# A change to a kernel

A Trainium2 kernel in raw Bass. Each change is traced through the code before it is run; then its result is given, and at the end why.

## The inputs

From the reference program:

~~~python
D_MODEL = 1024
BATCH = 1
SEQ = 512
DEPTH = 2
GRID_W = 64
CTX_LEN = 256
HEAD_DIM = 64
D_CONV = 512
CONV_K = 31
NA_HEADS = 8
NA_MAX_ROWS = 8
NA_COLS = 16
WA_HEADS = 8
WA_KV_HEADS = 2
WA_WINDOW = 128
WA_BLOCK = 128
ROPE_BASE = 10000.0
EPS = 1e-6
D_NA = NA_HEADS * HEAD_DIM
D_WA = WA_HEADS * HEAD_DIM
D_WA_KV = WA_KV_HEADS * HEAD_DIM
SPLIT_SIZES = (2 * D_CONV, D_CONV, D_NA, D_NA, D_NA, D_NA, D_WA, D_WA_KV, D_WA_KV, D_WA, 3 * D_MODEL)
D_IN = sum(SPLIT_SIZES)
SPLIT_POINTS = tuple(int(v) for v in np.cumsum(SPLIT_SIZES)[:-1])
SPLIT_STARTS = (0,) + SPLIT_POINTS
N_MIXERS = 2
LRU_WIDTH = 1280
LRU_BLOCKS = 10
LRU_BLOCK_W = LRU_WIDTH // LRU_BLOCKS
LRU_CONV = 4
LRU_C = 8.0
N_HEADS = 16
N_KV = 4
GROUP = N_HEADS // N_KV
N_BRANCH = 3
CMP_BLOCK = 32
CMP_STRIDE = 16
CMP_HIDDEN = 256
SEL_BLOCK = 64
N_SELECT = 8
WINDOW = 512
Q_BLOCK = 64
FORCED_BONUS = 1e4
NEG = -1e30
Q_COLS = N_HEADS * HEAD_DIM
KV_COLS = 2 * N_KV * HEAD_DIM
D_FF = 3072
FFN_CONV = 3
def setup_inputs(seed=0):
    out = dict(first_inputs(seed))
    for name, value in second_inputs(seed + 1).items():
        if name != "x":
            out[name + "_2"] = value
    return out
def setup_inputs(seed=0):
    import zlib
    import numpy as np
    out = dict(_drawn_inputs(seed))
    spreads = {}
    factors = {'norm_g': 8.0,
     'b_ada': 3.615,
     'conv_b': 8.0,
     'cln_g': 8.0,
     'cln_b': 8.0,
     'na_q_norm': 8.0,
     'na_k_norm': 8.0,
     'na_rpb': 8.0,
     'wa_q_norm': 8.0,
     'wa_k_norm': 8.0,
     'wa_sink': 8.0,
     'lru_gate_b_2': 180.096,
     'nsa_cmp_b1_2': 64.0,
     'ffn_conv_b_2': 30.648,
     'lru_norm_g_2': 64.0,
     'lru_conv_b_2': 64.0,
     'lru_gate_w_2': 47.424,
     'lru_a_param_2': 62.04,
     'nsa_norm_g_2': 8.0,
     'nsa_w_in_2': 3.337,
     'nsa_cmp_pos_2': 8.0,
     'nsa_cmp_w1_2': 5.437,
     'nsa_cmp_w2_2': 4.496,
     'nsa_w_out_2': 3.132,
     'ffn_norm_g_2': 8.0,
     'lru_w_in_2': 8.0,
     'lru_conv_w_2': 8.0,
     'lru_w_out_2': 8.0}
    for name, (base, spread) in spreads.items():
        noise = np.random.default_rng([zlib.crc32(name.encode()), seed]).standard_normal(out[name].shape)
        drawn = base * np.exp(spread * noise) if base else spread * noise
        out[name] = jnp.asarray(drawn.astype(out[name].dtype))
    for name, factor in factors.items():
        out[name] = (out[name] * factor).astype(out[name].dtype)
    return out
~~~

## The kernel

This version passes the check below. Parts that the changes do not touch are left out, as marked.

~~~python
import itertools
import math
from contextlib import ExitStack
import numpy as np
import concourse.bass as bass
from concourse import mybir
F32 = mybir.dt.float32
F32R = mybir.dt.float32r
ALU = mybir.AluOpType
ACT = mybir.ActivationFunctionType
AX = mybir.AxisListType
S = 512
# ... lines 13 to 17 left out
NRAW = 3
NSPL = 3
# ... lines 20 to 34 left out
SM_N = _n
# ... lines 36 to 49 left out
        self.count, self.latest, self.at, self.seen = {}, {}, {}, {}
# ... lines 51 to 57 left out
    def did(self, name, *keys, by=1):
        n = self.count[name] = self.count.get(name, 0) + by
        self.latest[name.split("_")[0]] = (name, n)
        for k in keys:
            self.at.setdefault(k, []).append((name, n))
        return self.sem(name), by
# ... lines 64 to 66 left out
    def due(self, who, *keys):
        need, seen = {}, self.seen.setdefault(who, {})
        for k in listed(keys):
            for name, n in (self.known[k] if self.known is not None else ()):
                if n > seen.get(name, 0):
                    need[name] = seen[name] = n
        return [(self.sem(name), n) for name, n in sorted(need.items())]
# ... lines 74 to 77 left out
        self.slot, self.after = {}, {}
    def take(self, name):
        i = self.idle.pop(0)
        self.slot[name], self.after[name] = i, self.free[i]
    def release(self, name, *keys):
        i = self.slot[name]
        assert i not in self.idle
        self.idle.append(i)
        self.free[i] = list(keys)
    def of(self, name):
        return self.slots[self.slot[name]]
# ... lines 89 to 98 left out
        self.banks, self.free, self.held, self.after = banks, free, {}, {}
    def take(self, name, which):
        self.held[name] = which
        self.after[name] = listed([self.free[i] for i in which])
        for i in which:
            self.free[i] = None
    def release(self, name, *keys):
        for i in self.held[name]:
            self.free[i] = list(keys)
    def of(self, name):
        return self.banks[self.held[name][0]]
class Inert:
    def then_inc(self, sem, by): return self
    def wait_ge(self, sem, n): return self
    def matmul(self, *a, **k): return self
    def transpose(self, *a, **k): return self
    def activation(self, *a, **k): return self
    def preload_act_table_set(self, *a): return self
    def tensor_copy(self, *a, **k): return self
    def tensor_tensor(self, *a, **k): return self
# ... lines 119 to 133 left out
R768 = [(0, 512, 0), (512, 256, 512)]
# ... lines 135 to 196 left out
class Plan:
    def __init__(self, PS, STAT, T, U):
        self.pairs, self.stat = Ring(PS), Ring(STAT)
        self.tmp = self.T_ring = Ring(T)
        self.W, self.wj, self.parts = [], {}, {}
        self.steps, self.sub = {}, {}
        self.orders, self.banks, self.pts = {}, {}, {}
        self.begin()
        for L in range(2):
            self.mix(L)
        self.tmp = Ring(U)
# ... lines 208 to 211 left out
    def chunk(self, name, part, args):
        self.wj[name, part] = len(self.W)
        self.W.append(args)
    def linear(self, name, parts):
        self.pairs.take(name)
        self.parts[name] = parts
        for i, (args, _) in enumerate(parts):
            self.chunk(name, i, args)
# ... lines 220 to 234 left out
    def rms(self, sq):
        for k in range(8):
            self.tmp.take(("h", sq, k))
            if k:
                self.tmp.release(("h", sq, k - 1), ("hl", sq, k - 1))
        self.tmp.release(("h", sq, 7), ("hl", sq, 7))
    def mod_end(self, c):
        halves = (("row", c, 0), ("row", c, 1))[:1 if c >= 0 else 2]
        for x in halves:
            self.tmp.take(x)
        self.pairs.release(("mod", c), ("row", c))
        self.pairs.take(("modt", c))
        for x in halves:
            self.tmp.release(x, ("modt", c))
        self.pairs.release(("modt", c), ("modv", c))
# ... lines 250 to 256 stand in the diff
        for i in range(6):
            self.pairs.take(("x", i))
            self.pairs.release(("x", i), ("x", i))
        self.pairs.take("roots0")
# ... lines 261 to 264 left out
    def border(self):
        self.win(("cb", 1, 0), 1, 512)
        self.win(("ca", 1, 0), 1, 0)
        for k in range(8):
            self.tick(3, k)
# ... lines 270 to 273 left out
    def win(self, name, L, col):
        self.linear(name, [((f"w_in{L}", col // 128, 0, 1024, 1), list(range(8)))])
    def mix(self, L):
# ... lines 277 to 282 left out
        for m in range(8):
            nm = ("wo", L, m)
            self.linear(nm, [((f"w_o{L}", m, 0, 1024, 1), list(range(8)))])
# ... lines 286 to 304 left out
    def branch(self, L, br):
# ... lines 306 to 380 left out
        for ph in range(5):
# ... lines 382 to 391 left out
            steps, at = [], {k: list(v) for k, v in late.items()}
            for kind, m, col in chunks:
                for k, v in chain(kind, m).items():
                    at.setdefault(len(steps) + k, []).extend(v)
                steps += lin(kind, m, col)
            n = len(steps)
# ... lines 398 to 407 left out
                    at.setdefault(1 if f else 18, []).extend(to)
            made, late = woven(steps, at, 0, n, heads(ph - 1))
            order += tapped(made, 3 if L == 0 else 5, ph > 0) + ([("gate", L, br, ph - 1, f) for f in range(2)] if ph else [])
        assert not late
# ... lines 412 to 420 stand in the diff
        def merge(m):
            return lin("mg", m, cm) + [("mgev", ("mg", L, br, m))]
        def proj(m):
            nm = ("pj", L, br, m)
# ... lines 425 to 437 left out
        for m in range(4):
            steps, at = lin("cg", m, 1024), (3, 5, 2, 2)[m]
            order += beside(steps[0:at] + conv[m] + steps[at:] + [("cgev", ("cg", L, br, m))])
# ... lines 441 to 447 left out
        return order + (tick(30) + tick(31) + [("modend", L, 2)] if L == 0 else [])
    def attn(self, L, br):
# ... lines 450 to 453 left out
        p2, p3 = lent.slots
        B = self.banks[L, br] = Banks([p2[:, 0:512], p2[:, 512:1024], p3[:, 0:512], p3[:, 512:1024]],
                                      [lent.free[0], lent.free[0], lent.free[1], lent.free[1]])
        pt = self.pts[L, br] = Ring([0, 1])
        turn, tmp, pairs = 0, self.tmp, self.pairs
        for u in order:
            kind, nm = u[0], u[1]
            if kind == "lin":
                if u[2] == 0:
                    woven = nm[0] in ("ak", "aq", "av", "ag") or nm[0] == "mg" and nm[3] < 3 + br
                    self.linear(nm, [((u[3], u[4], 0, 128 * u[5], POOLED if woven and L and br else 1), list(range(u[5])))])
# ... lines 465 to 620 left out
        self.bank, self.mbank = Ring(banks[0:5], free[0:5]), Ring(banks[5:8], free[5:8])
# ... lines 622 to 631 left out
        bank, tmp = self.bank, self.tmp
# ... lines 633 to 646 left out
        elif u[0] in ("vt", "gt"):
# ... lines 648 to 714 left out
        at = {(2, 4): [("const",)], (5, 3): [("gt", ("n", 20))], (5, 5): [("gl", 0)], (5, 7): [("gl", 1)], (6, 1): [("gl", 2)], (6, 3): [("gl", 3)],
              (12, 4): [("hid", 0)], (13, 0): [("c2", 0)], (13, 4): [("c2out", 0)], (16, 2): [("hid", 1)], (16, 6): [("c2", 1)], (17, 0): [("c2out", 1)]}
# ... lines 717 to 785 left out
def build(nc, t, out):
    ctx = ExitStack()
    def sb(name, shape, dt=F32, stack=ctx):
        return stack.enter_context(nc.sbuf_tensor(name, shape, dt))
    with ctx:
        X = sb("X", [128, 8, S])
        RAW = [sb(f"RAW{i}", [128, 1024]) for i in range(NRAW)]
        WH = [sb(f"WH{i}", [128, 1024], F32R) for i in range(NSPL)]
        WL = [sb(f"WL{i}", [128, 1024], F32R) for i in range(NSPL)]
        CO = sb("CO", [128, 512])
        MODS = [sb(f"MOD{i}", [128, 24, 2]) for i in range(2)]
        AB = sb("AB", [128, 8, 2])
        EPSC = sb("EPSC", [128, 1])
# ... lines 799 to 805 stand in the diff
        SMA = sb("SMA", [128, SM_1], F32, both)
        with ExitStack() as first:
            sb("gapx", [128, 16 * NT], F32, first)
            MW = [sb(f"MW{i}", [128, 512], F32, first) for i in range(NMOD)]
# ... lines 810 to 813 left out
        HH, HL, Y, CC, CSG, APD, CGH, CGL = ([None, None] for _ in range(8))
        OO, QA, QB, KA, KB, VV, QG, PT, AGH, AGL = ({} for _ in range(10))
        MKR, IDR, RC, ER, BS, BT = ([None, None] for _ in range(6))
        for L in range(2):
# ... lines 818 to 908 left out
        ident, ones, bones, rmat = (CO[:, 128 * i:128 * i + 128] for i in range(4))
        sems = ExitStack()
        E = Events(lambda name: sems.enter_context(nc.semaphore("s_" + name)))
        did, due, here = E.did, E.due, E.here
        P = Plan([PS[:, i, :] for i in range(4)], [STAT[:, i, :] for i in range(8)], T, U)
        pairs, stat = P.pairs, P.stat
        def smc(a, b):
            return SMA[:, a:b] if a < SM_1 else SM[:, a - SM_1:b - SM_1]
        def sm(name, a=0, n=None):
            o, w = SM_AT[name]
            return smc(o + a, o + a + (w - a if n is None else n))
        def xa(k, a0, n):
            return X[:, k, a0:a0 + n] if a0 < S else XC2[:, k, a0 - S:a0 - S + n]
        def buf(name):
            return (P.T_ring if name in P.T_ring.slot else P.tmp).of(name)
        def was(name):
            return (P.T_ring if name in P.T_ring.slot else P.tmp).after[name]
# ... lines 926 to 928 left out
        half = {j: i % NSPL for i, j in enumerate(rounded)}
        earlier = {j: ("wfree", rounded[i - NSPL]) if i >= NSPL else None for i, j in enumerate(rounded)}
        def sp_loads(sp, upto):
            while done["sync"] <= min(upto, len(P.W) - 1):
# ... lines 933 to 936 left out
                sp.dma_start(RAW[j % NRAW][:, 0:n], t[name][i, :, c0:c0 + n]).then_inc(*did(f"q_w{j % NRAW}", ("raw", j), by=16))
                done["sync"] += 1
        def act_split(act, upto):
            while done["act"] <= min(upto, len(P.W) - 1):
                j = done["act"]
                n, how = P.W[j][3:5]
                if how and how != POOLED:
                    for w in due("act", ("raw", j), earlier[j]):
                        act.wait_ge(*w)
                    act.activation(WH[half[j]][:, 0:n], RAW[j % NRAW][:, 0:n], ACT.Copy).then_inc(*did("act_whi", ("whi", j)))
                done["act"] += 1
        def dve_split(dve, upto):
            while done["dve"] <= min(upto, len(P.W) - 1):
                j = done["dve"]
                n, how = P.W[j][3:5]
                if how == 1:
                    for w in due("dve", ("whi", j)):
                        dve.wait_ge(*w)
                    dve.tensor_tensor(WL[half[j]][:, 0:n], RAW[j % NRAW][:, 0:n], WH[half[j]][:, 0:n].bitcast(F32), ALU.subtract).then_inc(*did("dve_wlo", ("wlo", j)))
                done["dve"] += 1
        def pool_split(pool, its):
            for j in its:
                n = P.W[j][3]
                for w in due("pool", ("whi", j)):
                    pool.wait_ge(*w)
                done["turn"] += 1
                pool.tensor_tensor(WL[half[j]][:, 0:n], RAW[j % NRAW][:, 0:n], WH[half[j]][:, 0:n].bitcast(F32), ALU.subtract).then_inc(*did("pool_wlo", ("wlo", j), ("turn", done["turn"])))
        def pool_weights(pool, upto):
            while done["pool"] <= min(upto, len(P.W) - 1):
                j = done["pool"]
                n, how = P.W[j][3:5]
                if how == POOLED:
                    for w in due("pool", ("raw", j), earlier[j], ("turn", done["turn"])):
                        pool.wait_ge(*w)
                    pool.tensor_copy(WH[half[j]][:, 0:n], RAW[j % NRAW][:, 0:n]).then_inc(*did("pool_whi", ("whi", j)))
                    pool_split(pool, [j])
                done["pool"] += 1
        def ahead(name, part=0):
            return P.wj[name, part] + NSPL - 1
        def pe_linear(pe, name, rhs, ranges, need, among=None):
# ... lines 977 to 979 left out
            for part, (_, ks) in enumerate(parts):
# ... lines 981 to 995 left out
                mm.then_inc(*did("pe_lin", ("wfree", j), ("lin", name) if part == len(parts) - 1 else ("linpart", name, part)))
# ... lines 997 to 1050 left out
        def dve_rms(dve, sq, hh, hl, need, scale_of, bias_of, split=None):
# ... lines 1052 to 1054 left out
            def low(k):
                h = buf(("h", sq, k))
                for q, (a0, n, c) in enumerate(ranges):
# ... lines 1058 to 1060 left out
                    if bi is None:
                        dve.tensor_tensor(lo, h[:, a0:a0 + n], hi, ALU.subtract).then_inc(*did("dve_h", ("hl", sq, k)))
                    else:
                        dve.scalar_tensor_tensor(lo, h[:, a0:a0 + n], bi, hi, ALU.add, ALU.subtract).then_inc(*did("dve_h", ("hl", sq, k)))
# ... lines 1065 to 1077 left out
        def act_rms(act, sq, hh, bias_of, split=None):
            for k in range(8):
# ... lines 1080 to 1082 left out
                for q, (a0, n, c) in enumerate(R768 if sq == "in" else R512):
                    for w in due("act", ("hx", sq, k, q), ("sh0", k // 2) if sq == "in" else None):
                        act.wait_ge(*w)
                    if bias_of(k, q) is None:
                        act.activation(hh[:, k, a0:a0 + n], h[:, a0:a0 + n], ACT.Copy).then_inc(*did("act_h", ("hh", sq, k, q)))
# ... lines 1088 to 1128 left out
        def dve_context_low(dve, k):
            for w in due("dve", ("hhc", k)):
                dve.wait_ge(*w)
            dve.scalar_tensor_tensor(HL[1][:, k, S:NT], context(k), MODS[1][:, k, 1:2], HH[1][:, k, S:NT].bitcast(F32), ALU.add, ALU.subtract).then_inc(*did("dve_h", ("hlc", k)))
# ... lines 1133 to 1148 left out
        def sp_begin(sp):
            sp.dma_start(SMA[:, :], t["sm"][:, 0:SM_1]).then_inc(*did("q_sm", ("sm",), by=16))
# ... lines 1151 to 1163 left out
        def pe_begin(pe):
# ... lines 1165 to 1169 left out
            for i in range(8, 32):
# ... lines 1171 to 1173 left out
                if i == 18:
# ... lines 1175 to 1177 left out
                    for a0, n, c in R768:
                        mm = pe.matmul(ps[:, c:c + n], ones, DG[:, a0:a0 + n], start=True, stop=True)
                    mm.then_inc(*did("pe_sq", ("roots",)))
        def pe_turn(pe, i):
# ... lines 1182 to 1184 left out
            for k in range(8):
                mm = pe.transpose(ps[:, 128 * k:128 * k + 128], XT[i][:, 128 * k:128 * k + 128], ident)
            mm.then_inc(*did("pe_x", ("xp", i)))
        def pe_piece(pe, i):
            c, k = divmod(i, 8)
            for w in due("pe", ("mw", i), ("cs",), ("row0", c - 2) if c >= 2 else pairs.after["mod0"]):
                pe.wait_ge(*w)
            pe.matmul(rows0(c)[0:2, :], CS[:, 2 * k:2 * k + 2], MW[i % NMOD][:, :], start=(k == 0), stop=(k == 7)).then_inc(*did("pe_mod", ("mm0", i)))
        def pe_turn0(pe, c):
            for w in due("pe", ("row0", c), ("co",), ("ab0", c - 2) if c >= 2 else pairs.after["modt0"]):
                pe.wait_ge(*w)
            for m in range(4):
                mm = pe.transpose(turned0(c)[:, 2 * m:2 * m + 2], ROW[0:2, c % 2, 128 * m:128 * m + 128], ident[0:2, 0:2])
            mm.then_inc(*did("pe_modt", ("turn0", c)))
        def act_row0(act, c):
            for w in due("act", ("mm0", 8 * c + 7), ("turn0", c - 2) if c >= 2 else None):
                act.wait_ge(*w)
            act.activation(ROW[0:2, c % 2, :], rows0(c)[0:2, :], ACT.Copy).then_inc(*did("act_row", ("row0", c)))
        def pe_mod_end(pe, c):
            ps = pairs.of(("modt", c))
            if ("modt", c) in KEEP_OWN:
                for w in due("pe", pairs.after["modt", c], ("co",)):
                    pe.wait_ge(*w)
                spare["part"] = ps[:, 768:1024]
                pe_keep(pe, KEEP_OWN["modt", c])
            for w in due("pe", ("row", c), pairs.after["modt", c], ("co",)):
# ... lines 1211 to 1227 stand in the diff
            dst = MODS[L][:, m0:m0 + n, :]
            key = ("mods",) if 0 <= c < 3 else None
# ... lines 1230 to 1242 stand in the diff
                act.dma_start(XT[i][:, :], src).then_inc(*did(f"q_xt{i}", ("xt", i), by=16))
# ... lines 1244 to 1252 stand in the diff
                    act.wait_ge(*w)
                act.activation(XQ[:, :], XT[i][:, :], ACT.Square, accum_out=NM[:, i:i + 1]).then_inc(*did("act_sq", ("xsum", i)))
            act_row0(act, 0)
            for w in due("act", ("root0", 0)):
# ... lines 1257 to 1263 left out
        def dve_begin(dve):
            for w in due("dve", ("sm",)):
                dve.wait_ge(*w)
            dve.tensor_scalar(B1, sm("b_ada0", 8, 8), 1.0, None, ALU.add).then_inc(*did("dve_mod", ("b1",)))
            for i in range(6):
                for w in due("dve", ("xp", i)):
# ... lines 1270 to 1278 stand in the diff
            dve_turn0(dve, 0)
            for w in due("dve", ("root0", 2)):
                dve.wait_ge(*w)
            dve.scalar_tensor_tensor(NM[:, 24:30], NM[:, 16:22], -0.5, NM[:, 16:22], ALU.mult, ALU.mult).then_inc(*did("dve_rs", ("root0", 3)))
            for w in due("dve", ("root0", 3)):
# ... lines 1284 to 1288 left out
            for i in range(6):
                for w in due("dve", ("root0", 5), ("co",)):
                    dve.wait_ge(*w)
                dve.tensor_scalar(DG[:, 128 * i:128 * i + 128], ident, NM[:, 16 + i:17 + i], None, ALU.mult).then_inc(*did("dve_rs", ("dg",)))
# ... lines 1293 to 1295 left out
        def dve_turn0(dve, c):
# ... lines 1297 to 1299 left out
            dve.tensor_tensor(MODS[0][:, 2 * c:2 * c + 2, :], ps[:, 0:4].rearrange("p (k q) -> p k q", k=2), sm("b_ada0", 2 * c, 2).unsqueeze(2).broadcast_to([128, 2, 2]), ALU.add).then_inc(*did("dve_mod", ("sh0", c)))
            for f in range(2):
                k = 2 * c + f
                dve.tensor_scalar(AB[:, k, :], ps[:, 4 + 2 * f:6 + 2 * f], B1[:, k:k + 1], sm("norm_g0", k, 1), ALU.add, ALU.mult).then_inc(*did("dve_mod", ("ab0", c)))
        def dve_decay(dve):
            ap_ = sm("a_param")
            for w in due("dve", ("sm",), ("lin", ("wo", 1, 0))):
# ... lines 1307 to 1313 left out
        def dve_softplus(dve):
            ap_ = sm("a_param")
# ... lines 1316 to 1343 left out
            dve.tensor_tensor(C8[:, 5, :], C8[:, 5, :], C8[:, 4, :], ALU.add).then_inc(*did("dve_c8", ("c8c",)))
            for w in due("dve", ("c8c",)):
                dve.wait_ge(*w)
            dve.tensor_scalar(C8[:, 6, :], C8[:, 5, :], -8.0, None, ALU.mult).then_inc(*did("dve_c8", ("c8done",)))
# ... lines 1348 to 1361 stand in the diff
            return lambda k: (HH[L][:, k, :], HL[L][:, k, :])
        def hneed(L):
            sq = "in" if L == 0 else ("o", 0)
            return lambda k: ("hl", sq, k)
        def following(L, m, kind):
            return P.wj[(kind, 1, 1), 0] if (L, m) == (1, 0) else ahead((kind, L, m))
# ... lines 1368 to 1375 left out
        def pe_conv(pe, L):
            here("pe", ("conv", L))
            FIRST = {(0, 0): {2: lambda: pe_turn0(pe, 3)}, (1, 0): {2: lambda: pe_tick(pe, 3, 5), 4: lambda: pe_tick(pe, 3, 6), 6: lambda: pe_tick(pe, 3, 7)}}
            for m in range(4):
                pe_linear(pe, ("cb", L, m), hsrc(L), RX[L], hneed(L), FIRST.get((L, m)))
# ... lines 1381 to 1383 left out
        def act_conv(act, L):
            here("act", ("conv", L))
            for m in range(4):
# ... lines 1387 to 1391 left out
                for w in due("act", ("lin", ("cb", L, m)), was(("csg", L, m))):
# ... lines 1393 to 1397 left out
        def dve_taps(dve, L):
            cw = SM_AT[f"conv_w{L}"][0]
            for group in (((0,), (1,), (2,), (3,)) if L == 0 else ((0, 1), (2, 3))):
                for k in range(31):
                    for m in group:
                        for a0, n, o in segs(L):
                            src, wt = APD[L][m][:, o - 15 + k:o - 15 + k + n], smc(cw + 31 * m + k, cw + 31 * m + k + 1)
                            dst = CC[L][:, m, a0:a0 + n]
                            if k == 0:
                                for w in due("dve", ("glu", L, m)):
                                    dve.wait_ge(*w)
                                dve.tensor_scalar(dst, src, wt, sm(f"conv_b{L}", m, 1), ALU.mult, ALU.add).then_inc(*did("dve_tap", ("tap", L, m, k, a0)))
                            else:
                                for w in due("dve", ("tap", L, m, k - 1, a0)):
                                    dve.wait_ge(*w)
                                dve.scalar_tensor_tensor(dst, src, wt, dst, ALU.mult, ALU.add).then_inc(*did("dve_tap", ("tap", L, m, k, a0), ("tap", L, m, k)))
# ... lines 1414 to 1438 left out
        def act_ln(act, L, u):
            ntk = NTK[L]
            for m in range(4) if u[0] in ("ln1", "ln3") else ():
# ... lines 1442 to 1445 left out
                else:
                    for w in due("act", ("lny", L, m), ("sm",)):
                        act.wait_ge(*w)
                    act.activation(CC[L][:, m, :], CC[L][:, m, :], ACT.Silu, bias=sm(f"cln_b{L}", m, 1), scale=sm(f"cln_g{L}", m, 1)).then_inc(*did("act_ln", ("lns", L, m)))
            if u[0] == "ln2":
                act_rsqrt(act, ("ln", L), ntk)
            if u[0] == "ln4":
# ... lines 1453 to 1455 left out
                act.activation(CGH[L][:, m, :], CSG[L][:, m, :], ACT.Copy).then_inc(*did("act_g", ("cgh", L, m)))
        def dve_ln(dve, L, u):
# ... lines 1458 to 1481 left out
            if u[0] == "ln4":
# ... lines 1483 to 1488 left out
                dve.tensor_tensor(CGL[L][:, m, :], CSG[L][:, m, :], CGH[L][:, m, :].bitcast(F32), ALU.subtract).then_inc(*did("dve_g", ("cgl", L, m)))
# ... lines 1490 to 1502 left out
        def ranges_of(L, kind):
            return R768 if kind in ("ak", "av") else RX[L]
# ... lines 1505 to 1518 left out
        spare = {}
        def pe_keep(pe, n):
            if n:
                dst = spare["part"]
            for _ in range(n):
                pe.matmul(dst, ident, CO[:, 0:256], start=False, stop=False, skip_group_check=True)
        def pe_step(pe, L, u):
            nm, k, n = u[1], u[2], u[5]
            ps, j = pairs.of(nm), P.wj[nm, 0]
            hi, lo = WH[half[j]], WL[half[j]]
# ... lines 1529 to 1534 left out
                xh, xl, need = *hsrc(L)(k), [hneed(L)(k), ("hlc", k) if L and nm[0] in ("ak", "av") else None]
            if k == 0 and nm in KEEP_OWN:
                for w in due("pe", pairs.after[nm], ("co",)):
                    pe.wait_ge(*w)
                spare["part"] = ps[:, 768:1024]
# ... lines 1540 to 1546 stand in the diff
            if k == n - 1:
                mm.then_inc(*did("pe_lin", ("wfree", j), ("lin", nm)))
        def pe_attn(pe, L, br):
            here("pe", ("attn", L, br))
            B = P.banks[L, br]
            for u in P.orders[L, br]:
                pe_keep(pe, KEEP.get(u, 0))
# ... lines 1554 to 1571 left out
                elif u[0] == "tick":
# ... lines 1573 to 1577 left out
        def pe_norm(pe, L, br, u):
# ... lines 1579 to 1586 left out
            else:
                for w in due("pe", (nm, "y"), pairs.after[nm, "p3"]):
                    pe.wait_ge(*w)
                pe.matmul(pairs.of((nm, "p3"))[:, 0:S], rmat, buf((nm, "q"))[:, 0:S], start=True, stop=True).then_inc(*did("pe_nrm", (nm, "rot")))
# ... lines 1591 to 1620 left out
        def pe_rows(pe, L, br, u, B):
            p, f, half = u[3:]
# ... lines 1623 to 1672 left out
        def act_set(act, L, br):
            for w in due("act", ("attn", L, br), ("co",)):
                act.wait_ge(*w)
            act.activation(KB[L, br][64:65, :, :].rearrange("p s (a n) -> p (s a) n", n=128), ones[64:65, :].unsqueeze(1).broadcast_to([1, 12, 128]), ACT.Copy).then_inc(*did("act_mk", ("kone", L, br)))
            if br:
                for w in due("act", ("attn", L, br), ("wmask", L)):
                    act.wait_ge(*w)
                act.activation(IDR[L][:, :], ident, ACT.Copy).then_inc(*did("act_mk", ("masks", L)))
                act.activation(MKR[L][:, :], PT[L, 1][0][:, 0:256], ACT.Copy).then_inc(*did("act_mk", ("masks", L)))
        def act_attn(act, L, br):
# ... lines 1683 to 1687 left out
            for u in P.orders[L, br]:
# ... lines 1689 to 1706 left out
                elif u[0] == "yhl":
# ... lines 1708 to 1710 left out
                    act.activation(HH[L][:, k, 0:ntk], Y[L][:, k, :], ACT.Copy).then_inc(*did("act_yh", ("yh", L, k)))
                elif u[0] == "out":
                    act_out(act, L, br, nm, u[2])
                elif u[0] == "vev":
                    for dst, src in moved(br, "av", buf((nm, "v")), pairs.of(nm), NT):
                        for w in due("act", ("lin", nm), was((nm, "v"))):
                            act.wait_ge(*w)
                        act.activation(dst, src, ACT.Copy).then_inc(*did("act_v", (nm, "v")))
# ... lines 1719 to 1738 left out
                elif u[0] == "split":
# ... lines 1740 to 1742 left out
                    for dst, src in gated(L, br, AGH[L, br][:, m, :], OO[L, br][:, m, :]):
                        for w in due("act", ("gated", L, br, m, 0), ("gated", L, br, m, 1), ("attnout", L, br)):
                            act.wait_ge(*w)
                        act.activation(dst, src, ACT.Copy).then_inc(*did("act_g", (nm, "hi")))
# ... lines 1747 to 1768 left out
        def act_out(act, L, br, nm, f):
# ... lines 1770 to 1781 left out
            for dst, at, key in to:
                for w in due("act", done_, scores_read(L, br, p - 1, f), ("attn", L, br)):
                    act.wait_ge(*w)
                act.activation(dst, y[at:at + 64, 0:n], ACT.Copy).then_inc(*did("act_st", (nm, key), (nm, "out", f)))
        def act_rows(act, L, br, u, B):
            p, f, half = u[3:]
            a0, n = (512, 256) if half else (0, 512)
            row = QB[L, br][64:65, f, a0:a0 + n]
            for w in due("act", ("rowt",) + u[1:], (("aq", L, br, p), "out", f)):
                act.wait_ge(*w)
            act.activation(row, B.of(u)[0:1, 0:n], ACT.Copy, scale=-1.0).then_inc(*did("act_row", ("row",) + u[1:]))
        def act_sink(act, L, br, u):
            p, f = u[3:]
            before = ("sk", L, br, p, 0) if f else ("sk", L, br, p - 1, 1) if p else ("ez", L)
            for half, (a0, n, c) in enumerate(RX[L]):
                row = QB[L, br][64:65, f, a0:a0 + n]
                for w in due("act", ("row", L, br, p, f, half), before):
                    act.wait_ge(*w)
                act.activation(ER[L][half][64:65, 0:n], row.bitcast(F32), ACT.Exp, bias=sm(f"sink{L}", 2 * p + f, 1)[64:65, :]).then_inc(*did("act_row", ("es", L, br, p, f, half)))
# ... lines 1801 to 1814 left out
        def dve_attn(dve, L, br, tg):
# ... lines 1816 to 1819 left out
            for u in P.orders[L, br]:
# ... lines 1821 to 1829 left out
                elif u[0] == "set":
                    for w in due("dve", ("sm",), ("attn", L, br)):
                        dve.wait_ge(*w)
                    dve.tensor_scalar(QG[L, br][:, :], sm(f"wa_q{L}" if br else f"na_q{L}"), 0.125, None, ALU.mult).then_inc(*did("dve_qg", ("qg", L, br)))
# ... lines 1834 to 1862 left out
                elif u[0] == "split":
# ... lines 1864 to 1866 left out
                    for (dst, src), (hi, _) in zip(gated(L, br, AGL[L, br][:, m, :], OO[L, br][:, m, :]), gated(L, br, AGH[L, br][:, m, :].bitcast(F32), OO[L, br][:, m, :])):
                        for w in due("dve", (nm, "hi"), ("gated", L, br, m, 0), ("gated", L, br, m, 1), ("attnout", L, br)):
                            dve.wait_ge(*w)
                        dve.tensor_tensor(dst, src, hi, ALU.subtract).then_inc(*did("dve_g", (nm, "lo")))
# ... lines 1871 to 1875 left out
                elif u[0] in ("pjev", "paev"):
                    m, by, key = nm[3], ("cm" if u[0] == "paev" else "mg",) + nm[1:], "yc" if u[0] == "paev" else "yp"
# ... lines 1878 to 1880 left out
                    dve.tensor_tensor(sg, sg, pairs.of(nm)[:, 0:ntk], ALU.mult).then_inc(*did("dve_y", (key,) + nm[1:]))
# ... lines 1882 to 1884 left out
                elif u[0] == "yhl":
# ... lines 1886 to 1888 left out
                    dve.tensor_tensor(HL[L][:, k, 0:ntk], Y[L][:, k, :], HH[L][:, k, 0:ntk].bitcast(F32), ALU.subtract).then_inc(*did("dve_yl", ("yl", L, k)))
# ... lines 1890 to 1910 left out
        def dve_rotate(dve, L, nm):
            q0, b, p3 = buf((nm, "q")), buf((nm, "s")), pairs.of((nm, "p3"))
            for w in due("dve", (nm, "rot"), (nm, "y"), ("rope", L)):
                dve.wait_ge(*w)
            dve.tensor_tensor(b[:, 0:S], p3[:, 0:S], RC[L][:, S:2 * S], ALU.mult).then_inc(*did("dve_q", (nm, "b")))
# ... lines 1916 to 1919 left out
        def dve_out(dve, L, br, nm, f):
            kind, p, n = nm[0], nm[3], tokens(L, nm[0])
            y = buf((nm, "q"))
            if kind == "ak":
                dst, hi, key = (KB[L, br][0:64, 0, 0:n], KA[L, br][0:64, 0, 0:n], "h0") if f == 0 else (KB[L, br][0:64, 1, 0:n], KA[L, br][64:128, 1, 0:n], "p1")
            else:
                dst, hi, key = (QA[L, br][64:128, 0, 0:n], QA[L, br][0:64, 0, 0:n], "h0") if f == 0 else (QA[L, br][64:128, 1, 0:n], QB[L, br][64:128, 1, 0:n], "p1")
            for w in due("dve", (nm, key), scores_read(L, br, p - 1, f), ("attn", L, br)):
                dve.wait_ge(*w)
            dve.tensor_tensor(dst, y[64 * f:64 * f + 64, 0:n], hi.bitcast(F32), ALU.subtract).then_inc(*did("dve_st", (nm, "out", f)))
        def dve_max(dve, L, br, u, B):
# ... lines 1931 to 1936 left out
            if t_ < 4 and not br:
                p3, kind_ = ps.rearrange("p (a n) -> p a n", a=2), (0, 1, 1, 2)[t_]
                dve.tensor_tensor_reduce(p3, p3, BS[L][:, kind_:4:3 - kind_, :], 1.0, -1e38, ALU.add, ALU.max, mx[:, t_:t_ + 1]).then_inc(*did("dve_mx", ("mx",) + u[1:]))
            elif t_ < 0:
# ... lines 1941 to 1943 left out
                dve.scalar_tensor_tensor(mx[:, 0:4], mx[:, 0:4], sm(f"sink{L}", 2 * p + f, 1), mx[:, 8:12], ALU.max, ALU.max).then_inc(*did("dve_mx", ("mxs", L, br, p, f, 0)))
            elif t_ == 4:
                dve.tensor_reduce(mx[:, 4:6], ps.rearrange("p (a n) -> p a n", a=2), AX.X, ALU.max).then_inc(*did("dve_mx", ("mx",) + u[1:]))
                if br:
                    for w in due("dve", ("mx",) + u[1:]):
                        dve.wait_ge(*w)
                    dve.tensor_scalar(mx[:, 4:6], mx[:, 4:6], sm(f"sink{L}", 2 * p + f, 1), None, ALU.max).then_inc(*did("dve_mx", ("mxs", L, br, p, f, 1)))
# ... lines 1951 to 1965 left out
        def pool_attn(pool, L, br):
            ntk = NTK[L]
            pool_weights(pool, P.wj[("ak", L, br, 0), 0] + 1)
# ... lines 1969 to 1977 left out
            for u in P.orders[L, br]:
# ... lines 1979 to 1982 left out
                elif u[0] == "out" and not (L and br):
# ... lines 1984 to 1988 left out
                    else:
                        to = [(QB[L, br][64:128, 1, 0:n], 64, "p1")] if f else [(QB[L, br][0:64, 0, 0:n], 0, "p0")]
                    for dst, at, key in to:
                        for w in due("pool", (nm, "y2") if br else (nm, "y"), scores_read(L, br, p - 1, f), ("turn", done["turn"])):
# ... lines 1993 to 2000 stand in the diff
                    pool_bias_by_key(pool, L, 2 * u[3] + u[4] + 1, [("ba", L, br, u[3], u[4], k) for k in (2, 3)])
                elif u == ("split", ("ag", L, br, 0)):
                    here("pool", ("attnout", L, br))
                elif u[0] == "gate":
# ... lines 2005 to 2021 left out
        def sp_attn(sp, L):
            sp_loads(sp, P.wj[("ak", L, 1, 0), 0] + 2)
# ... lines 2024 to 2027 left out
        def sp_lru(sp):
            sp_loads(sp, P.wj[("rx", 0), 0] + 4)
            for w in due("sync", ("mix", 1), ("sqm", ("o", 1), 7)):
                sp.wait_ge(*w)
            sp.dma_start(SM[:, :], t["sm"][:, SM_1:]).then_inc(*did("q_sm2", ("sm2",), by=16))
# ... lines 2033 to 2068 left out
        def dve_mix(dve, L):
# ... lines 2070 to 2078 left out
            for m in range(8):
# ... lines 2080 to 2086 left out
                if (L, m) == (0, 4):
                    for q in range(2):
                        for w in due("dve", ("mods",), ("sm",)):
                            dve.wait_ge(*w)
                        dve.scalar_tensor_tensor(AB[:, :, q], MODS[1][:, 8:16, q], 1.0, sm("norm_g1"), ALU.add, ALU.mult).then_inc(*did("dve_ab", ("ab", 1)))
# ... lines 2092 to 2126 left out
        def act_next(act, sq, m):
            if sq in NEXT:
# ... lines 2129 to 2131 left out
                act.activation(xh[:, m, :], X[:, m, 0:S], ACT.Identity, scale=sm(NEXT[sq], m, 1)).then_inc(*did("act_h", ("xh", sq, m)))
            act_square(act, sq, m, ("x2", sq, m))
            if sq == LAST:
# ... lines 2135 to 2137 left out
                act.activation(y, X[:, m, 0:S], ACT.Identity, scale=sm("final_g", m, 1)).then_inc(*did("act_fy", ("fy", m)))
# ... lines 2139 to 2152 left out
        def dve_next(dve, sq, m):
# ... lines 2154 to 2156 left out
            dve.scalar_tensor_tensor(xl[:, m, :], X[:, m, 0:S], sm(NEXT[sq], m, 1), xh[:, m, :].bitcast(F32), ALU.mult, ALU.subtract).then_inc(*did("dve_h", ("xl", sq, m)))
# ... lines 2158 to 2164 left out
        def act_ffn(act, i):
            for m in range(24):
# ... lines 2167 to 2177 left out
                act.activation(FGH[i][:, m, :], u, ACT.Copy).then_inc(*did("act_g", ("fgh", i, m)))
# ... lines 2179 to 2182 left out
        def dve_ffn(dve, i):
            sq = FFN_IN[i]
            cw, cb = SM_AT[f"ffn_cw{i}"][0], SM_AT[f"ffn_cb{i}"][0]
            for m in range(24):
# ... lines 2187 to 2213 left out
                dve.tensor_tensor(FGL[i][:, m, :], u, FGH[i][:, m, :].bitcast(F32), ALU.subtract).then_inc(*did("dve_g", ("fgl", i, m)))
# ... lines 2215 to 2228 left out
        def pe_recur(pe, m):
# ... lines 2230 to 2238 left out
            mm.then_inc(*did("pe_gate", ("gmm", m), ("wfree", j)))
# ... lines 2240 to 2270 left out
        def act_round(act, m):
# ... lines 2272 to 2274 left out
            act.activation(XS[m % 3][:, 0, :], buf((nm, "xc"))[:, 0:S], ACT.Copy).then_inc(*did("act_xs", (nm, "hi")))
        def act_gates(act, m):
# ... lines 2277 to 2280 left out
            act.activation(RG[:, m, :], pp[:, 0:S], ACT.Sigmoid, bias=sm("gate_b", m, 1)).then_inc(*did("act_rg", ("rgate", m)))
            act.activation(IG[:, m, :], pp[:, 512:1024], ACT.Sigmoid, bias=sm("gate_b", 10 + m, 1)).then_inc(*did("act_rg", ("igate", m)))
# ... lines 2283 to 2299 left out
        def act_low(act, m):
            for w in due("act", ("rym", m)):
                act.wait_ge(*w)
            act.activation(LGh[:, m, :], buf((("ry", m), "g"))[:, 0:S], ACT.Copy).then_inc(*did("act_g", ("lgh", m)))
        def dve_lru(dve):
            for turn in range(12):
# ... lines 2306 to 2312 left out
                if turn < 10:
# ... lines 2314 to 2316 left out
                    dve.tensor_tensor(XS[turn % 3][:, 1, :], buf((nm, "xc"))[:, 0:S], XS[turn % 3][:, 0, :].bitcast(F32), ALU.subtract).then_inc(*did("dve_xs", (nm, "lo")))
# ... lines 2318 to 2340 left out
        def dve_low(dve, m):
            for i in LOWS[m]:
                for w in due("dve", ("lgh", i), ("rym", i)):
                    dve.wait_ge(*w)
                dve.tensor_tensor(LGl[:, i, :], buf((("ry", i), "g"))[:, 0:S], LGh[:, i, :].bitcast(F32), ALU.subtract).then_inc(*did("dve_g", ("lgl", i)))
        def dve_taken(dve, m):
# ... lines 2347 to 2356 left out
            dve.tensor_scalar(xc, pa[:, 0:S], smc(cw + 4 * m, cw + 4 * m + 1), sm("lru_conv_b", m, 1), ALU.mult, ALU.add).then_inc(*did("dve_c", (nm, "c", 0)))
# ... lines 2358 to 2405 left out
        def pool_nsa(pool):
# ... lines 2407 to 2415 left out
            for u in P.norder:
# ... lines 2417 to 2419 left out
                elif u[0] == "q0":
# ... lines 2421 to 2424 left out
                    pool.tensor_copy(by_tile(Q2[0][64:128, :, :], qt), QCO[64:128, 0:4, qt:qt + 1].broadcast_to([64, 4, 128])).then_inc(*did("pool_q", ("q0c", qt), ("pool", "n", turn)))
# ... lines 2426 to 2440 left out
                elif u[0] == "q2":
# ... lines 2442 to 2451 left out
                    pool.tensor_copy(to[64:128, :, :].rearrange("p h (t q) -> p h t q", t=4), QCO[64:128, 4 * g:4 * g + 4, :].unsqueeze(3).broadcast_to([64, 4, 4, 128])).then_inc(*did("pool_q", ("q2c", g), ("pool", "n", turn)))
# ... lines 2453 to 2475 left out
        def pe_nsa_linear(pe, u):
# ... lines 2477 to 2482 left out
            if k == 7:
                mm.then_inc(*did("pe_lin", ("wfree", j), ("lin", nm)))
# ... lines 2485 to 2492 left out
        def pe_compress(pe, u):
            kv = u[1]
            if u[0] == "w1":
# ... lines 2496 to 2502 left out
                mm.then_inc(*did("pe_acc", ("wlo", j), ("wfree", j), *([("accm", kv)] if (m, c) == (1, 1) else [])))
# ... lines 2504 to 2516 left out
            mm.then_inc(*did("pe_acc", ("c2", kv)))
        def pe_compressed(pe, u):
            qt, ps = u[1], nbank.of(u)
            if u[0] == "c1":
# ... lines 2521 to 2525 left out
                mm.then_inc(*did("pe_cs", ("cs",) + u[1:]))
# ... lines 2527 to 2577 left out
        def act_nsa(act):
            here("act", ("nsa",))
            for u in P.norder:
# ... lines 2581 to 2586 left out
                elif u[0] == "const":
                    for w in due("act", ("nmask",)):
                        act.wait_ge(*w)
                    act.activation(MKN[:, :], TBH[0][:, 0:128], ACT.Copy).then_inc(*did("act_mk", ("masks", "n")))
# ... lines 2591 to 2637 left out
                    act.activation(by_tile(Q2[g % 2][64:68, :, :], qt), mbank.of(u)[0:4, 0:512].rearrange("p (h q) -> p h q", h=4), ACT.Copy).then_inc(*did("act_row", ("nrow", g, qt)))
# ... lines 2639 to 2949 left out
        for write in programs:
# ... lines 2951 to 3027 left out
    pairs = [(0, 0), (0, 3), (1, 0), (1, 1), (2, 1), (2, 2), (3, 2), (3, 3)]
# ... lines 3029 to 3036 left out
def layout(i):
# ... lines 3038 to 3054 left out
    sm = np.zeros((128, SM_N), np.float32)
# ... lines 3056 to 3101 left out
~~~

## The check

Each version is built for the chip and then run in the instruction-level simulator with its race detector on. The run must end, and the outputs must be finite and agree with the reference within bounds. A version can fail by a data race, a semaphore race, a deadlock, NaN or inf, wrong values, a read of memory that it has not written, or a refusal by the build. The simulator fills memory that was never written with NaN and refuses most reads of bytes that still belong to an earlier tile. The race detector takes semaphore waits and drains, with what follows from them, as order. Queue order serves between TensorE's matmuls and transposes, except in the row-tile case below; on another engine it does not order a compute instruction's write after an earlier compute instruction's read, whatever the distance. It also counts as data races, when nothing orders them, two engines on one PSUM bank and 32-partition quadrant, reads included; two matmuls from different row tiles of one tiling mode into one bank and quadrant; and two Pool instructions in which different Q7 cores both read or both write the same 16 partitions, the cores being counted from each operand's start partition. A wait on an engine's compute instruction covers its earlier compute instructions. Most reads of SBUF or PSUM bytes last written under another tensor's name are refused, padding included.

## Change 1, to the kernel above

~~~diff
--- before.py
+++ after.py
@@ -250,7 +250,7 @@
     def tick(self, c, k):
         if k == 0:
             self.pairs.take(("mod", c))
-        self.chunk(("mod", c, k), 0, ("w_ada0g", k, 0, 1024, 2) if c < 0 else ("w_ada1", 8 * c + k, 0, 768, 2 if c < 3 else 0))
+        self.chunk(("mod", c, k), 0, ("w_ada0g", k, 0, 1024, 0) if c < 0 else ("w_ada1", 8 * c + k, 0, 768, 0))
     def begin(self):
         self.pairs.take("mod0")
         self.pairs.take("modt0")
@@ -412,9 +412,9 @@
         order += [("split", ("ag", L, br, m)) for m in range(4)]
         spots = iter(range(-2, 30))
         def beside(steps):
-            out = list(steps)
+            out, half_ = list(steps), len(steps) // 2
             if L == 0 and not br and (i := next(spots)) >= 0:
-                out += tick(i)
+                out[half_:half_] = tick(i)
             return out
         def tick(i):
             return ([("modend", L, i // 8 - 2)] if i % 8 == 1 and i > 8 else []) + [("tick", i // 8 - 1, i % 8)]
@@ -799,7 +799,6 @@
         STAT = sb("STAT", [128, 8, 8])
         PS = ctx.enter_context(nc.psum_tensor("PS", [128, 4, 1024], F32))
         CS = sb("CS", [128, 16])
-        C4 = sb("C4", [128, 8, 4], F32R)
         both = ExitStack()
         T = [sb(f"T{i}", [128, NT], F32, both) for i in range(6)]
         XC2 = sb("XC2", [128, 8, NCTX], F32, both)
@@ -1211,17 +1210,17 @@
                 pe.wait_ge(*w)
             for m in range(6 if c >= 0 else 8):
                 f, i = (0, m) if c >= 0 else divmod(m, 4)
-                mm = pe.transpose(ps[:, 4 * m:4 * m + rows_of(c)], buf(("row", c, f))[0:rows_of(c), 128 * i:128 * i + 128], ident[0:rows_of(c), 0:rows_of(c)])
+                mm = pe.transpose(ps[:, 4 * m:4 * m + 2], buf(("row", c, f))[0:2, 128 * i:128 * i + 128], ident[0:2, 0:2])
             mm.then_inc(*did("pe_modt", ("modt", c)))
-        def rows_of(c):
-            return 2 if c == 3 else 4
         def act_mod_end(act, c):
-            n = 768 if c >= 0 else 512
-            for f in range(1 if c >= 0 else 2):
-                row = buf(("row", c, f))
-                for w in due("act", ("mm", c, 7), was(("row", c, f))):
+            ps = pairs.of(("mod", c))
+            for g in range(1 if c == 3 else 3 if c >= 0 else 4):
+                name, a0, n = (("row", c, 0), 256 * g, 256) if c >= 0 else (("row", c, g // 2), 256 * (g % 2), 256)
+                if c == 3:
+                    n = 768
+                for w in due("act", ("mm", c, 7), was(name)):
                     act.wait_ge(*w)
-                act.activation(row[0:rows_of(c), 0:n], pairs.of(("mod", c))[0:rows_of(c), n * f:n * f + n], ACT.Copy).then_inc(*did("act_row", ("row", c)))
+                act.activation(buf(name)[0:2, a0:a0 + n], ps[32 * g:32 * g + 2, 0:n], ACT.Copy).then_inc(*did("act_row", ("row", c)))
         def dve_mod_end(dve, c):
             n, L, m0 = (6, 1, 6 * c) if c >= 0 else (8, 0, 16)
             p3 = pairs.of(("modt", c))[:, 0:4 * n].rearrange("p (m q) -> p m q", m=n)
@@ -1230,13 +1229,7 @@
             gate = ("gates", L) if c in (-1, 2, 3) else None
             for w in due("dve", ("modt", c), ("sm",)):
                 dve.wait_ge(*w)
-            dve.tensor_tensor(dst, p3[:, :, 0:2], sm(f"b_ada{L}", m0, n).unsqueeze(2).broadcast_to([128, n, 2]), ALU.add).then_inc(*did("dve_mod", ("modb", c), *([("modv", c), gate] if c == 3 else [])))
-            if c == 3:
-                return
-            for w in due("dve", ("modb", c)):
-                dve.wait_ge(*w)
-            dve.tensor_tensor(dst, dst, p3[:, :, 2:4], ALU.add).then_inc(*did("dve_mod", ("modv", c), *[x for x in (key, gate) if x]))
-        cs3 = CS[:, :].rearrange("p (k q) -> p k q", k=8)
+            dve.tensor_tensor(dst, p3[:, :, 0:2], sm(f"b_ada{L}", m0, n).unsqueeze(2).broadcast_to([128, n, 2]), ALU.add).then_inc(*did("dve_mod", ("modv", c), *[x for x in (key, gate) if x]))
         def act_begin(act):
             for i in range(6):
                 src = t["x"][128 * i:128 * i + 128, :] if i < 4 else t["ctx"][128 * (i - 4):128 * (i - 4) + 128, :]
@@ -1244,9 +1237,6 @@
             for w in due("act", ("sm",)):
                 act.wait_ge(*w)
             act.activation(CS[:, :], sm("cc"), ACT.Silu).then_inc(*did("act_cs", ("cs",)))
-            for w in due("act", ("cs",)):
-                act.wait_ge(*w)
-            act.activation(C4[:, :, 0:2], cs3, ACT.Copy).then_inc(*did("act_cs", ("c2",)))
             act.preload_act_table_set("natural_log_exp_and_others")
             for i in range(6):
                 for w in due("act", ("xt", i), ("xsum", i - 1) if i else None):
@@ -1270,9 +1260,6 @@
                     dve.wait_ge(*w)
                 dst = X[:, :, 128 * i:128 * i + 128] if i < 4 else XC2[:, :, 128 * i - S:128 * i - S + 128]
                 dve.tensor_copy(dst, pairs.of(("x", i)).rearrange("p (k n) -> p k n", k=8)).then_inc(*did("dve_x", ("x", i)))
-            for w in due("dve", ("c2",)):
-                dve.wait_ge(*w)
-            dve.tensor_tensor(C4[:, :, 2:4], cs3, C4[:, :, 0:2].bitcast(F32), ALU.subtract).then_inc(*did("dve_c4", ("c4",)))
             for w in due("dve", [("xsum", i) for i in range(6)]):
                 dve.wait_ge(*w)
             dve.tensor_scalar(NM[:, 8:14], NM[:, 0:6], 1.0 / 1024, EPS, ALU.mult, ALU.add).then_inc(*did("dve_rs", ("root0", 0)))
@@ -1348,14 +1335,17 @@
             dve.tensor_scalar(C8[:, 7, :], C8[:, 5, :], 8.0, None, ALU.mult).then_inc(*did("dve_c8", ("c8done",)))
         def pe_tick(pe, c, k):
             j, ps = P.wj[("mod", c, k), 0], pairs.of(("mod", c))
-            whole = not P.W[j][4]
-            for w in due("pe", ("raw" if whole else "wlo", j), ("c4",), ("cs",), pairs.after["mod", c]):
+            for w in due("pe", ("raw", j), ("cs",), pairs.after["mod", c]):
                 pe.wait_ge(*w)
-            spare["part"] = ps[:, 768:1024] if 0 <= c and k < 7 else None
-            for q, wt in enumerate((RAW[j % NRAW],) if whole else (WH[half[j]], WL[half[j]])):
-                for a0, n, o in R768 if c >= 0 else [(0, 512, 0), (512, 512, 512)]:
-                    mm = pe.matmul(ps[0:2 if whole else 4, o:o + n], CS[:, 2 * k:2 * k + 2] if whole else C4[:, k, :], wt[:, a0:a0 + n], start=(k == 0 and q == 0), stop=(k == 7 and (whole or q == 1)))
-            mm.then_inc(*did("pe_mod", ("mm", c, k), ("wlo", j) if whole else ("wfree", j)))
+            spare["mod"] = ps[:, 768:1024] if k < 7 else None
+            c2, raw = CS[:, 2 * k:2 * k + 2], RAW[j % NRAW]
+            if c == 3:
+                for a0, n, o in R768:
+                    mm = pe.matmul(ps[0:2, o:o + n], c2, raw[:, a0:a0 + n], start=(k == 0), stop=(k == 7))
+            else:
+                for g in range(3 if c >= 0 else 4):
+                    mm = pe.matmul(ps[32 * g:32 * g + 2, 0:256], c2, raw[:, 256 * g:256 * g + 256], start=(k == 0), stop=(k == 7))
+            mm.then_inc(*did("pe_mod", ("mm", c, k), ("wlo", j)))
         def nothing(*a):
             return None
         def hsrc(L):
@@ -1540,7 +1530,7 @@
                 pe_keep(pe, KEEP_OWN[nm])
             for w in due("pe", ("wlo", j), pairs.after[nm], need):
                 pe.wait_ge(*w)
-            spare["part"] = ps[:, 768:1024] if k < n - 1 else None
+            spare["part"] = ps[:, 768:1024] if k < n - 1 else spare.get("mod")
             for a, w_, c in ranges_of(L, nm[0]):
                 for q, (wt, x) in enumerate(((hi, xh), (hi, xl), (lo, xh))):
                     mm = pe.matmul(ps[:, c:c + w_], wt[:, 128 * k:128 * k + 128], x[:, a:a + w_], start=(k == 0 and q == 0), stop=(k == n - 1 and q == 2))
@@ -1993,8 +1983,6 @@
                             pool.wait_ge(*w)
                         done["turn"] += 1
                         pool.tensor_copy(dst, y[at:at + 64, 0:n]).then_inc(*did("pool_st", (nm, key), (nm, "out", f), ("turn", done["turn"])))
-                elif u[0] == "tick":
-                    pool_split(pool, [P.wj[("mod",) + u[1:], 0]])
                 elif u[0] == "max" and not br and u[5] == 3 and (u[3], u[4]) != (3, 1):
                     pool_bias_by_query(pool, L, 2 * u[3] + u[4] + 1, [("mx", L, br, u[3], u[4], j) for j in range(4)])
                 elif u[0] == "st" and not br and u[5] == 3 and (u[3], u[4]) != (3, 1):
~~~

### Trace

1. Hunks in order.
 - `tick`: the `how` field becomes 0 for every modulation chunk.
 - `beside`: the tick list moves from the end to `half_`.
 - `C4` goes (8*4*4 = 128 bytes a partition).
 - `pe_mod_end`: transposes of 2 rows, not 4; `rows_of` goes.
 - `act_mod_end`: copies from PSUM partitions 32g..32g+1, columns 0:256.
 - `dve_mod_end`: one add; keys `modb` go.
 - `act_begin`, `dve_begin`: the C4 writes and keys `c2`, `c4` go.
 - `pe_tick`: fp32 matmuls from `RAW`, one column tile per 256 columns; `spare["mod"]` is new.
 - `pe_step`: its last step falls back to `spare.get("mod")`.
 - `pool_attn`: the split at a tick goes.

2. Weight chunk life. Is RAW freed and is it loaded before the read? `pe_tick` waits `("raw", j)`, fed by `did(f"q_w{j % NRAW}", ("raw", j), by=16)`. The last matmul records `("wlo", j)`, as the old `whole` branch did. `act_split` tests `if how and how != POOLED`, `dve_split` tests `how == 1`, and `pool_weights` tests `how == POOLED`; each skips a chunk with 0. No splitter therefore publishes a second `wlo` for j. The wait lines of `sp_loads` are left out; chunks of c = 3 already used this key. `rounded` is also left out. The WH slots of remaining chunks are guarded by `earlier[j]`, wfree of the third previous rounded chunk, and `wfree` still comes from `pe_step`. The missing `wfree` of a tick matters only if a tick is in `rounded`, and c = 3 chunks were not waited on that way.

3. PSUM layout of a tick. A pair is 1024 fp32, two banks. For c = -1: g = 0..3, outputs `ps[0:2]`, `ps[32:34]`, `ps[64:66]`, `ps[96:98]`, columns 0:256, all in the first bank. For c = 0..2: g = 0..2. Does the `start` of g = 1 at k = 0 clear g = 0? The Trainium skill's PSUM page says a zero region is the bank times the quadrants written; M = 2 rounds to one quadrant, and each g has its own. At k = 1..7 start is False and the bits of columns 0:256 are set. At k = 7 stop is True for each g. All have K = 128, so the row tile is the same and no row-tile collision arises. The stationary operand is `CS[:, 2*k:2*k+2]`, fp32, and the moving one is fp32 with 256 columns: dtypes agree. Start partition 96 is one of the legal column tiles 0/32/64/96 on the TensorE page. Whether the builder infers that position is not printed.

4. Row copies. c = 1: g = 0,1,2 gives row columns 0, 256, 512 from partitions 0, 32, 64; 768 in all, equal to the chunk width, and T has NT = 768 columns. c = -1: g = 0,1 go to `("row",-1,0)` at 0 and 256, g = 2,3 to `("row",-1,1)` at 0 and 256; `divmod(m, 4)` reads 128*i up to 512 in each. c = 3: g = 0 alone with n = 768 from partitions 0:2, matching its R768 matmuls. The copy moves partition 96 to 0; start partitions are quadrant aligned, and `act_out` copies between different starts too. `("row", c)` is recorded per copy, so PE waits for the highest count, which covers all four.

5. Transposed values. The output is `ps[:, 4*m:4*m+2]`, and DVE reads `p3[:, :, 0:2]`, exactly those columns; columns 2:4 are unwritten but no longer read. The add waits `("modt", c)` and `("sm",)`, then records `modv`, key and gate. The pair's release waits on `modv`, which still exists. The removed second add held the hi/lo sum; full fp32 needs none.

6. Removed keys. `("c4",)` was waited only in `pe_tick` in the printed code, and `("cs",)` remains there. `("c2", kv)` in `pe_compress` is another key. Removing C4 before `both` shifts every later tensor equally by 128 bytes, so the overlays among them keep their relative places.

7. Keeper matmuls. They write `spare["part"]`, 256 columns of the second bank, all partitions, start=False. Can one hit a modulation result? Results for c = -1..2 lie in the first bank. For c = 3, columns 512:768 share the second bank but keepers use 768:1024, disjoint, and no start is issued. ACT reads the first bank only for c = -1..2, so no bank is shared with a keeper.

8. Stale `spare`. `spare["mod"]` is set after the wait on `pairs.after["mod", c]`, and set to None at k = 7, before modend. Tick 7 now leaves `spare["part"]` alone. Mid-linear, that part belongs to the linear being accumulated, whose next `pe_step` sets it again. After ticks 30 and 31, `spare["part"]` may still name the mod 2 pair. The old code had None there; a keeper count on the following unit would have passed None to `matmul`, and KEEP is unchanged. After a linear's last step the value is the same mod part that the old trailing tick set. For c = -1 it was None and is now a held pair.

9. Pair count with the tick mid-linear. At i = 8 the holders are mod -1, mod 0 and the linear: three of four. At i = 9 modend releases mod -1 before taking modt: still three. Some ticks fall in the linears that also hold `conv[m]`; whether that list takes pairs is in left-out lines. The tick is traced by the same order for plan and engines, so chunk numbers follow the order of use.

10. Deadlock. Take chunks j linear, j+1 tick, j+2 linear. Loading j+4 into j+1's RAW slot needs PE to run the tick midway in linear j. For the tick PE waits for raw j+1, whose load SP issues before that of j+2. No chain comes back to an ACT evacuation of linear j. `pe_mod_end` at i = 9 waits for `("row", -1)`, whose copies wait for `mm(-1, 7)`, issued at i = 7, a full linear before. Pool no longer takes part in any tick.

11. Weighing. The riskiest new access is the four-column-tile write and its copy out; `("mm", c, 7)` orders the copy, and the separate quadrants keep `start` apart. Left-out KEEP and conv units, and the builder's view of start partition 96, leave some doubt. The forecast is that the version passes.

Verdict before the run: it passes the check (chance of passing: 77 in 100).

### Result

The version passed the check. It also gave the right result on a Trainium2 chip.

## Why change 1 passed

A near version failed with a data race:

~~~text
PsumBankConflict: PSUM bank conflict (core 0): PE WRITE(PS) and the earlier PE WRITE(PS) both use PSUM bank 4, partitions 0-31, and nothing orders them: the earlier instruction is PE instruction #2252 and engine PE is only synchronized with PE instructions through #2238. PSUM collision: two Tensor Engine matmuls from different row tiles (stationary operands at SBUF partitions 0 and 32, tiling mode 32x128) write the same PSUM bank quadrant (partitions 0-127 and 0-127) without ordering. The PE array runs different row tiles of one tiling mode concurrently; on trn2 this is NRT error 1004 (PSUM_COLLISION) at 4 or more fp32 columns per matmul and silently wrong sums at 1-2 columns.
[cut]
~~~

From that version to this one (the hunks that bear on the fault; one other is left out):

~~~diff
--- before.py
+++ after.py
@@ -1206,19 +1209,17 @@
             for w in due("pe", ("row", c), pairs.after["modt", c], ("co",)):
                 pe.wait_ge(*w)
-            row = buf(("row", c))
             for m in range(6 if c >= 0 else 8):
-                p, i = (0, m) if c == 3 else (32 * (m // 2), m % 2)
-                mm = pe.transpose(ps[:, 4 * m:4 * m + 2], row[p:p + 2, 128 * i:128 * i + 128], ident[p:p + 2, p:p + 2])
+                f, i = (0, m) if c >= 0 else divmod(m, 4)
+                mm = pe.transpose(ps[:, 4 * m:4 * m + 2], buf(("row", c, f))[0:2, 128 * i:128 * i + 128], ident[0:2, 0:2])
             mm.then_inc(*did("pe_modt", ("modt", c)))
-        def mod_rows(c):
-            if c == 3:
-                return [(slice(0, 2), 768)]
-            return [(slice(32 * g, 32 * g + 2), 256) for g in range(3 if c >= 0 else 4)]
         def act_mod_end(act, c):
-            row, ps = buf(("row", c)), pairs.of(("mod", c))
-            for p, n in mod_rows(c):
-                for w in due("act", ("mm", c, 7), was(("row", c))):
+            ps = pairs.of(("mod", c))
+            for g in range(1 if c == 3 else 3 if c >= 0 else 4):
+                name, a0, n = (("row", c, 0), 256 * g, 256) if c >= 0 else (("row", c, g // 2), 256 * (g % 2), 256)
+                if c == 3:
+                    n = 768
+                for w in due("act", ("mm", c, 7), was(name)):
                     act.wait_ge(*w)
-                act.activation(row[p, 0:n], ps[p, 0:n], ACT.Copy).then_inc(*did("act_row", ("row", c)))
+                act.activation(buf(name)[0:2, a0:a0 + n], ps[32 * g:32 * g + 2, 0:n], ACT.Copy).then_inc(*did("act_row", ("row", c)))
         def dve_mod_end(dve, c):
             n, L, m0 = (6, 1, 6 * c) if c >= 0 else (8, 0, 16)
~~~

Except for c = 3, the change splits each modulation product by output partition: `ps[32 * g:32 * g + 2, 0:256]`. Those matmuls contract all 128 partitions, so they differ only in column tile, and each `start` clears its own quadrant.

The easy break is in turning the rows back into columns. All transposes of one `modt` write `ps[:, 4 * m:4 * m + 2]`, at most 32 columns of one bank, with no wait between them. The near version copied rows without moving them and transposed `row[p:p + 2, ...]` with `p = 32 * (m // 2)`. For c = -1, m = 0,1 start at partition 0 and m = 2,3 at 32. The message reports stationary operands at partitions 0 and 32, tiling mode 32x128, in bank 4; it does not name c or m, so m = 1 against m = 2 is likely.

Here `act.activation(buf(name)[0:2, a0:a0 + n], ps[32 * g:32 * g + 2, 0:n], ACT.Copy)` brings every piece to partitions 0:2, and `pe.transpose` reads `buf(("row", c, f))[0:2, ...]`. Every transpose then uses row tile 0, where queue order suffices.

The deciding rule, that row tiles of one mode may not write one bank and quadrant unordered, is in the message and on the Trainium skill's PSUM page.

The trace in hindsight. The forecast was right. Steps 3 and 4 carried most of it: separate quadrants for the products, and copies that reach row columns 0, 256 and 512. Step 3 tested row tiles for the tick matmuls only. Step 5, on the transposes, checked output columns and never the start partition of `buf(("row", c, f))[0:2, ...]`, so the near version's danger was not closed. Steps 2, 8 and 9 rested partly on left-out lines: `sp_loads`, `rounded`, `KEEP` and `conv`. The pass settles, for the build and the simulator, the doubts on output start partition 96, the stale `spare["part"]` and the pair count. The chip result was also right.

To carry over. When matmul results are spread over PSUM partitions 0, 32, 64 and 96 and then transposed into one bank, check the SBUF start partition of each transpose's operands: the column tiles are safe side by side, but short reads from different starts are different row tiles.
